# A change to a kernel

A Trainium2 kernel in raw Bass. Each change is traced through the code before it is run; then its result is given, and at the end why.

## The inputs

From the reference program:

~~~python
D_MODEL = 1024
BATCH = 1
SEQ = 1024
DEPTH = 1
HEAD_DIM = 64
D_ATTN = D_MODEL // 2
D_RWKV = D_MODEL - D_ATTN
N_Q_HEADS = D_ATTN // HEAD_DIM
N_KV_HEADS = max(1, N_Q_HEADS // 4)
Q_PER_KV = N_Q_HEADS // N_KV_HEADS
D_KV = N_KV_HEADS * HEAD_DIM
WINDOW = 128
BLOCK = 128
N_BUCKETS = 32
MAX_DISTANCE = 128
N_RWKV_HEADS = D_RWKV // HEAD_DIM
LORA_DECAY = 64
LORA_ICLR = 64
LORA_GATE = 128
RWKV_COLS = 3 * D_RWKV + LORA_DECAY + LORA_ICLR + LORA_GATE
RWKV_SPLITS = (D_RWKV, 2 * D_RWKV, 3 * D_RWKV, 3 * D_RWKV + LORA_DECAY, 3 * D_RWKV + LORA_DECAY + LORA_ICLR)
D_IN = D_ATTN + 2 * D_KV + RWKV_COLS
D_FF = 4 * D_MODEL
CONV_WIDTH = 3
NORM_EPS = 1e-6
GN_EPS = 64e-5
NEG_INF = -1e30
CHUNK = 64
D_MIX = D_MODEL
GLA_W = D_MIX // 2
GLA_HEADS = 4
GLA_DV = GLA_W // GLA_HEADS
GLA_DK = GLA_DV // 2
GLA_QK_W = GLA_HEADS * GLA_DK
GLA_GATE_RANK = 16
GLA_GATE_TAU = 16.0
HGRN_W = D_MIX // 4
HGRN_HEADS = 4
HGRN_DV = HGRN_W // HGRN_HEADS
HGRN_DK = 64
SB_HEADS = 4
def setup_inputs(seed=0):
    out = dict(first_inputs(seed))
    for name, value in second_inputs(seed + 1).items():
        if name != "x":
            out[name + "_2"] = value
    return out
def setup_inputs(seed=0):
    import zlib
    import numpy as np
    out = dict(_drawn_inputs(seed))
    spreads = {}
    factors = {'norm_mix_post': 3.331,
     'norm_ffn_pre': 3.561,
     'norm_ffn_post': 43.399,
     'sinks': 26.303,
     'ln_x_g': 3.662,
     'ln_x_b': 3.699,
     'conv_b': 3.426,
     'b_ada_2': 5.946,
     'w_gla_gate2_2': 3.281,
     'b_gla_gate_2': 8.0,
     'gla_norm_w_2': 72.068,
     'hgrn_norm_w_2': 96.241}
    for name, (base, spread) in spreads.items():
        noise = np.random.default_rng([zlib.crc32(name.encode()), seed]).standard_normal(out[name].shape)
        drawn = base * np.exp(spread * noise) if base else spread * noise
        out[name] = __import__('jax').numpy.asarray(drawn.astype(out[name].dtype))
    for name, factor in factors.items():
        out[name] = (out[name] * factor).astype(out[name].dtype)
    return out
~~~

## The kernel

This version passes the check below. Parts that the changes do not touch are left out, as marked.

~~~python
from contextlib import ExitStack, contextmanager
import numpy as np
import concourse.bass as bass
from concourse import mybir
ACT = mybir.ActivationFunctionType
ALU = mybir.AluOpType
F32 = mybir.dt.float32
F32R = mybir.dt.float32r
U32 = mybir.dt.uint32
AX_X = mybir.AxisListType.X
P = 128
T = 1024
D = 1024
KT = D // P
NB = T // P
# ... lines 16 to 23 left out
G_IN, G_OUT, G_FFN = 0, 20, 36
W_FFN = G_OUT + KT
# ... lines 26 to 30 left out
N_HEAD, N_FILL = 9, 12
N_PRE = N_HEAD + N_TOK2
# ... lines 33 to 39 stand in the diff
G_FILL = G_TOK + N_TOK2
G_OUT2 = G_FILL + N_FILL
# ... lines 42 to 48 left out
SHIFT_ORDER = (4, 5, 6, 7, 0, 1, 2, 3, 12, 8, 9, 10, 11, 13)
G_SHIFT, N_SHIFT = 6, len(SHIFT_ORDER)
# ... lines 51 to 105 left out
class InOrder:
    def __init__(self, eng):
        self.eng, self.busy = eng, False
        self.dma_start, self.snap, self.sem_inc = eng.dma_start, eng.snap, eng.sem_inc
# ... lines 110 to 113 left out
    def wait_ge(self, sem, value):
        self.settle()
        self.eng.wait_ge(sem, value)
# ... lines 117 to 123 left out
    def Fori(self, lo, hi):
        self.settle()
        with self.eng.Fori(lo, hi) as i:
            yield i
            self.settle()
def build(nc, dr, stop=99):
    with ExitStack() as ctx:
        sems = {}
        def S(name):
            if name not in sems:
                sems[name] = ctx.enter_context(nc.semaphore(name))
            return sems[name]
# ... lines 136 to 141 left out
        def later(event, value=0):
            sem, before = LATER[event]
            return S(sem), before + value
        def at(name, shape, unit, dt=F32, off=0):
            return nc.alloc_sbuf_tensor_at(name, shape, dt, offset=BASE + int(unit * UNIT) + off)
        w_raw = at("w_raw", [P, 2, KT, P], 0)
        w_hi = at("w_hi", [P, 2, KT, P], 2, F32R)
        w_lo = at("w_lo", [P, 2, KT, P], 4, F32R)
# ... lines 150 to 223 left out
        scr = at("scr", [P, 2, 2, 4, P], 43)
        v_raw = at("v_raw", [P, 2, KT, P], 46)
        p1 = at("p1", [P, 512], 36)
        w1 = at("w1", [P, 512], 36, off=UNIT // 2)
        cg = [at("cg0", [P, T], 26), at("cg1", [P, T], 37)]
        cv = at("cv", [P, T], 27)
# ... lines 230 to 236 stand in the diff
        f_hi = [x_hi[:, 0:4, 0:512], at("f_hi1", [P, 4, 512], 32, F32R)[:, :, :]]
        f_lo = [x_lo[:, 0:4, 0:512], at("f_lo1", [P, 4, 512], 36, F32R)[:, :, :]]
# ... lines 239 to 283 left out
        ps = ctx.enter_context(nc.psum_tensor("ps", [P, 8, 512], F32))
        def pair(b):
            return ps[:, b:b + 2, :].rearrange("p a b -> p (a b)")
# ... lines 287 to 300 left out
        f_dram = nc.dram_tensor("f_spill", (N_PAIR, P, T), F32).ap()
# ... lines 302 to 310 left out
        def z_banks(n):
# ... lines 312 to 315 left out
            first = ((6, 0, 2), (4, 2, 0))[p][(i - NB) % 3]
# ... lines 317 to 322 left out
        def z_view(n):
            b, banks = SB_STEPS[n // 2][1], z_banks(n)
            return ps[:, banks[0], (b - 4) * P:] if len(banks) == 1 else pair(banks[0])[:, b * P:]
# ... lines 326 to 339 left out
            return ps[:, 5 + h, :]
# ... lines 341 to 347 stand in the diff
            return g if isinstance(g, int) and g < G_IN2 else g - N_PASS * N_STEP - 2
# ... lines 349 to 377 left out
        def _(sp):
            def load(g, u):
                return sp.dma_start(w_raw[:, u, :, :], g.rearrange("o p (k c) -> p (o k) c", c=P))
            for u in range(2):
                load(dr["wall"][u:u + 1], u).then_inc(S(f"w_in{u}"), 16)
            for g in range(2, G_OUT):
                src = g if g < G_SHIFT else G_SHIFT + SHIFT_ORDER[g - G_SHIFT]
                sp.wait_ge(S("w_split"), g - 1)
                load(dr["wall"][src:src + 1], g % 2).then_inc(S(f"w_in{g % 2}"), 16)
            for lo, hi, back in ((G_OUT, G_OUT + KT, 0), (G_OUT + KT, G_FFN, KT)):
                with sp.Fori(lo // 2, hi // 2) as i:
                    for u in range(2):
                        g = sp.snap(2 * i + u - back)
                        src = dr["wall"][bass.ds(g, 1)]
                        sp.wait_ge(S("w_split"), 2 * i + u - 1)
# ... lines 393 to 423 stand in the diff
            for n in range(N_PASS * N_STEP):
# ... lines 425 to 439 stand in the diff
                    for q in range(2):
# ... lines 441 to 448 stand in the diff
                load(dr["wall"][src:src + 1], g % 2).then_inc(S(f"w_in{g % 2}"), 16)
                if g == G_OUT2 + 1:
                    sp.wait_ge(S("stage_out"), 16 * 2 * N_FILL)
                    sp.wait_ge(S("o2_mm"), NB)
                    for k in range(KT):
                        sp.dma_start(gate_of[k], fill_dram[4 + k]).then_inc(S("gate_back"), 16)
        @block.gpsimd
        def _(pool):
            def split(g, u, turn, first=False):
                pool.wait_ge(S(f"w_in{u}"), turn * 16)
                if not first:
                    pool.wait_ge(S("gemm_mm"), g - 1)
                nc.gpsimd.tensor_tensor(w_hi[:, u, :, :], w_raw[:, u, :, :],
                                        sm["one"].unsqueeze(2).to_broadcast([P, KT, P]), ALU.mult).then_inc(S("w_hi_done"), 1)
                pool.wait_ge(S("w_hi_done"), g + 1)
                nc.gpsimd.tensor_tensor(w_lo[:, u, :, :], w_raw[:, u, :, :], w_hi[:, u, :, :].bitcast(F32),
                                        ALU.subtract).then_inc(S("w_split"), 1)
# ... lines 466 to 468 left out
            for u in range(2):
                split(u, u, 1, first=True)
            with pool.Fori(1, G_OUT // 2) as i:
                for u in range(2):
                    split(2 * i + u, u, i + 1)
            pool.wait_ge(S("kkn_done"), 4)
            pool.wait_ge(*landed("rmask_in"))
            for c in range(N_CHUNK):
                if c >= 4:
                    pool.wait_ge(S("u_mm"), c - 3)
                nc.gpsimd.tensor_copy(xx[:, c % 4, :, :, :].rearrange("p x m c -> p (x m) c"),
# ... lines 480 to 492 stand in the diff
                tt_p(scr[:, q, 0, :, :], v_raw[:, q, 0:4, :], v_raw[:, q, 4:8, :], ALU.add).then_inc(later("s_sum")[0], 1)
            def third_sum(p, q, turn):
# ... lines 495 to 560 stand in the diff
            def chunk_end(b):
                if b:
                    pool.wait_ge(S("kh_done"), b)
                nc.gpsimd.tensor_tensor(e_end[:, :, :], c_b(b)[:, :, P - 1:P].to_broadcast([P, 4, P]), c_b(b),
                                        ALU.subtract).then_inc(S("d_done"), 1)
            def distances(b, l):
# ... lines 567 to 573 left out
                tt(e[:, :, :, 0:hw], ref, c_[:, :, :, 0:hw], ALU.subtract).then_inc(S("d_done"), 1)
                tt(e[:, :, :, hw:], c_[:, :, :, hw:], ref, ALU.subtract).then_inc(S("d_done"), 1)
# ... lines 576 to 607 left out
        def _(pe):
# ... lines 609 to 625 left out
            def half_sums(lane, i, j):
                pe.wait_ge(S(f"half_pair_{lane}"), 4 * i + j + 1)
                for t in range(4):
                    last = mm(half_bank(lane, i)[:, t:t + 1], half_pairs(lane, i, j)[:, t * P:(t + 1) * P], par("mean_all"),
                              start=(j == 0 and t == 0), stop=(j == 3), skip_group_check=True)
                last.then_inc(S(f"half_mm_{lane}"), 1)
            def half_spread(lane, i):
                pe.wait_ge(S(f"half_inv_{lane}"), i + 1)
                for t in range(4):
                    last = turned(half_bank(lane, i)[:, t * P:(t + 1) * P],
                                  sm[f"inv_{lane}"][:, t:t + 1].to_broadcast([P, P]), par("ident"))
                last.then_inc(S(f"half_bc_{lane}"), 1)
            def turn(src, b0):
# ... lines 639 to 966 left out
            def up_part(u, b, h, k0=0, k1=KT):
                for k in range(k0, k1):
                    pe.wait_ge(S("x_lo_done"), 16 + 8 * h + k + 1)
                    for w, x in ((w_hi, x_hi), (w_hi, x_lo), (w_lo, x_hi)):
                        last = mm(ps[:, b + h, :], w[:, u, k, :], x[:, k, hc(h)],
                                  start=(k == 0 and w is w_hi and x is x_hi), stop=(k == KT - 1 and w is w_lo),
                                  skip_group_check=True)
                return last
# ... lines 975 to 995 left out
            half_spread("b", 0)
            out_half(1, 4, 3)
            out_half(1, 5)
            half_sums("a", 1, 1)
            out_half(1, 6)
            out_half(1, 7, 0, 4)
            half_sums("a", 1, 2)
            out_half(1, 7, 4)
            pe.wait_ge(S("w_split"), G_FFN + 1)
            pe.wait_ge(S("gemm_evac"), G_FFN)
            pe.wait_ge(S("x_lo_done"), 24)
            up_part(0, 4, 0, 0, 4)
            half_sums("a", 1, 3)
            up_part(0, 4, 0, 4).then_inc(S("gemm_mm"), 1)
            half_spread("a", 1)
# ... lines 1011 to 1035 stand in the diff
            def product(q, i, b, fresh=False, across=None):
                hi, lo = moving[i]
                w1, w2 = (w_hi[:, q, 4 * i:4 * i + 4, :], w_lo[:, q, 4 * i:4 * i + 4, :]) if i < 2 else (slot_hi[i - 2], slot_lo[i - 2])
                for k in range(4):
                    if across is not None:
                        pe.wait_ge(*later("t_lo", across + k + 1))
                    mm(up_bank(q, b), w1[:, k, :], hi[:, k, :], start=(fresh and k == 0), stop=False, skip_group_check=True)
                    mm(up_bank(q, b), w1[:, k, :], lo[:, k, :], start=False, stop=False, skip_group_check=True)
# ... lines 1044 to 1071 stand in the diff
                pe.wait_ge(S("f_lo_done"), n + 1)
                hi, lo = f_part(f_hi, n), f_part(f_lo, n)
                for k in range(2):
                    for d in range(4):
                        mm(down_bank(dg, d), w_hi[:, u, 2 * d + k, :], hi[:, k, :], start=(j == 0 and k == 0), stop=False,
                           skip_group_check=True)
                        mm(down_bank(dg, d), w_hi[:, u, 2 * d + k, :], lo[:, k, :], start=False, stop=False, skip_group_check=True)
                        last = mm(down_bank(dg, d), w_lo[:, u, 2 * d + k, :], hi[:, k, :], start=False,
                                  stop=(j == N_STEP - 1 and k == 1), skip_group_check=True)
                last.then_inc(S("gemm_mm"), 1)
            pe.wait_ge(S("prod"), N_PAIR - 1)
            for n in range(N_STEP):
                down_step(n)
                if n == 8:
                    pe.wait_ge(*later("ada_back", 16))
                    pe.wait_ge(S("prod"), N_PAIR)
# ... lines 1088 to 1353 left out
        def _(eng):
            act = InOrder(eng)
            fn = act.op(nc.scalar.activation)
            def copy(out, in_):
                return fn(out, in_, ACT.Copy)
# ... lines 1359 to 1400 left out
            def attended(b):
                for g in range(2):
                    take(S("av_mm"), b + 1)
                    q = slice(64 * g, 64 * g + 64)
                    dst = proj[q, 0:4, b * P:(b + 1) * P]
# ... lines 1406 to 1543 left out
            def half_square(lane, i, k, src):
# ... lines 1545 to 1547 left out
                fn(half_squares(lane, i, k), src, ACT.Square).then_inc(S(f"half_sq_{lane}"), 1)
# ... lines 1549 to 1551 left out
            def mixed(h, k):
                g = G_OUT + KT * h + k
                act.wait_ge(S("gemm_mm"), g + 1)
                copy(y1[:, k, hc(h)], ps[:, 2 * (g % 2) + h, :]).then_inc(S("gemm_evac"), 1)
# ... lines 1556 to 1564 left out
            def scaled_high(h, k):
                act.wait_ge(S("h_done"), 8 * h + k + 1)
                copy(x_hi[:, k, hc(h)], y1[:, k, hc(h)]).then_inc(S("x_hi_done"), 1)
# ... lines 1568 to 1571 left out
            for i in range(KT):
# ... lines 1573 to 1579 left out
                for k in ((), (), (), (), (0, 1, 2), (3, 4, 5, 6), (7,), ())[i]:
# ... lines 1581 to 1600 stand in the diff
                    act.wait_ge(*later("t_sub", 4 * (t - 1) + k + 1))
                else:
# ... lines 1603 to 1662 stand in the diff
                    act.wait_ge(S("ada_acc"), n + 1)
                    act.dma_start(ada_w[:, :], dr["wada"][bass.ds(part, 1)].rearrange("o p t -> p (o t)")).then_inc(S("load0"), 16)
                slot_high(p + 1, 0, scr[:, 1 - q, 0, :, :])
                slot_high(p + 1, 1, scr[:, 1 - q, 0, :, :])
# ... lines 1667 to 1704 stand in the diff
            def x1_again(h, k):
                act.dma_start(x1_in[h][:, k, :], x1_dram.rearrange("p (k t) -> p k t", t=T)[:, k, hc(h)]).then_inc(S("x1_back"), 16)
            def ffn_square(h, k):
# ... lines 1708 to 1710 left out
                else:
                    act.wait_ge(S("gemm_mm"), G_DOWN + N_STEP * (2 * h + 2))
                    half_square("a", h + 2, k, down_bank(1, k - 4))
            def down_out(h, d):
                copy(f_acc[:, 4 + d, hc(h)], down_bank(1, d)).then_inc(later("down_cp")[0], 1)
# ... lines 1716 to 1724 left out
            def head_evict(h, k):
                g = G_IN2 + N_HEAD * h + k
                c = CHAN_OF[k]
                act.wait_ge(S("gemm_mm"), g + 1)
                out, src = proj2[:, c, hc(h)], ps[:, 2 * (g % 2) + h, :]
                if c in (0, 1):
                    i_ = fn(out, src, ACT.Copy, scale=SCALE)
                else:
                    i_ = fn(out, src, ACT.Silu if c in (2, 3) else ACT.Copy)
# ... lines 1734 to 1747 stand in the diff
                    for k in range(4, KT):
# ... lines 1749 to 1808 left out
            def fb_part(m):
                src = proj2[:, 4 + m, :]
# ... lines 1811 to 1985 left out
            def store(h, k):
                if h and k in y_pool:
                    act.wait_ge(S("res_pool"), KT // 2 + y_pool.index(k) + 1)
                else:
                    act.wait_ge(S("out_done"), KT * h + k + 1 - (len(y_pool) if h and k == KT - 1 else 0))
                act.dma_start(dr["out"][:, k * T + 512 * h:k * T + 512 * h + 512], y2[:, k, hc(h)]).then_inc(S("out_dma"), 16)
# ... lines 1992 to 2007 left out
        def _(eng):
# ... lines 2009 to 2290 left out
            def across_low(t, k):
                dve.wait_ge(*later("t_hi", 4 * t + k + 1))
                tt(t_lo[t][:, k, :], y1[:, k + (4 if t == 3 else 0), hc(1 if t == 2 else 0)],
                   t_hi[t][:, k, :].bitcast(F32), ALU.subtract).then_inc(later("t_lo")[0], 1)
            def across_second(k):
                dve.wait_ge(S("h_done"), 8 + 4 + k + 1)
                tt(y1[:, k, hc(0)], y1[:, 4 + k, hc(1)], y1[:, k, hc(0)], ALU.subtract).then_inc(later("t_sub")[0], 1)
            def across_third(k):
                dve.wait_ge(*later("t_sum", 4))
                tt(y1[:, k, hc(1)], y1[:, 4 + k, hc(1)], y1[:, k, hc(1)], ALU.subtract).then_inc(later("t_sub")[0], 1)
            def taps(dst, src, col):
# ... lines 2302 to 2359 stand in the diff
                    dve.wait_ge(S("load0"), 16 * n + 32)
                    stt(ada_sum[:, :], ada_w[:, :], sm["silu_c"][:, bass.ds(k, 1)], ada_sum[:, :], ALU.mult, ALU.add)\
                        .then_inc(S("ada_acc"), 1)
                c12(p, q)
                c21(p, q)
                gate_taps(p, q)
                val_taps(p, q)
                c11(p + 1, 1 - q)
                gated_product(p, q)
                c22(p + 1, 1 - q)
            dve.sem_inc(S("ada_acc"), 1)
            for gr in range(3):
                if gr:
                    dve.wait_ge(*later("ada_out", 16 * gr))
# ... lines 2374 to 2393 stand in the diff
                vcopy(f_acc[:, 4 * dg + d, hc(h)], down_bank(dg, d)).then_inc(later("down_cp")[0], 1)
# ... lines 2395 to 2400 left out
            def shifted_low(h, k):
                dve.wait_ge(S("x_hi_done"), 32 + 8 * h + k + 1)
                stt(x_lo[:, k, hc(h)], scaled_bank(h, k), sm["ada"][:, k:k + 1], x_hi[:, k, hc(h)].bitcast(F32),
                    ALU.add, ALU.subtract).then_inc(S("x_lo_done"), 1)
# ... lines 2405 to 2681 left out
def kernel(**inputs):
# ... lines 2683 to 2691 left out
    w_in = f["w_in"][0]
# ... lines 2693 to 2707 left out
    wall = np.concatenate([tiles(np.concatenate([w_q, w_rest], 1)), tiles(w_out), np.stack(ffn), tiles(in2),
# ... lines 2709 to 2757 left out
    arrays = dict(
        wall=wall, wada=f["w_ada_2"][0].reshape(KT, P, 3, D).transpose(0, 2, 1, 3).reshape(3 * KT, P, D), cst=cst, rmask=rmask, gmask=gmask, sbmask=sbmask, scan=scan,
# ... lines 2760 to 2762 left out
    dr = {k: nc.dram_tensor(k, v.shape, mybir.dt.from_np(v.dtype), kind="ExternalInput").ap() for k, v in arrays.items()}
    dr["out"] = nc.dram_tensor("out", (P, KT * T), F32, kind="ExternalOutput").ap()
# ... lines 2765 to 2767 left out
~~~

## The check

Each version is built for the chip and then run in the instruction-level simulator with its race detector on. The run must end, and the outputs must be finite and agree with the reference within bounds. A version can fail by a data race, a semaphore race, a deadlock, NaN or inf, wrong values, a read of memory that it has not written, or a refusal by the build. The simulator fills memory that was never written with NaN and refuses most reads of bytes that still belong to an earlier tile.

## Change 1, to the kernel above

~~~diff
--- before.py
+++ after.py
@@ -33,7 +33,7 @@
 IN2_ORDER = ([16] + [14, 15] + [12, 13] + [8, 9] + [10, 11] + list(range(21, 29))
              + [17, 18, 19, 20] + list(range(8)))
 N_PAIR = FFN_GROUPS * GROUP
-UP_ORDER = (2, 3, 0, 1, 2, 3)
+UP_ORDER = (2, 3, 0, 1, 2, 3, 4, 5)
 G_DOWN, N_PASS, N_STEP = G_FFN + len(UP_ORDER), 4, 16
 G_IN2 = G_DOWN + N_PASS * N_STEP
 G_TOK = G_IN2 + 2 * N_HEAD
@@ -230,7 +230,8 @@
         u2 = at("u2", [P, 512], 28, off=UNIT // 2)
         ada_sum = at("ada_sum", [P, T], 29)
         cg_first = at("cg_first", [P, T], 47)
-        cv_first = [at("cv_first0", [P, T], 36), at("cv_first1", [P, T], 44)]
+        cv_first = at("cv_first", [P, T], 36)
+        cg_third = at("cg_third", [P, T], 44)
         f_raw = [at("f_raw0", [P, KT, T], 6)[:, 4:8, 0:512], at("f_raw1", [P, KT, T], 22)[:, 0:4, 512:]]
         f_raw_b, f_hi_b, f_lo_b = (at(name, [P, 4, 512], unit, dt)
                                    for name, unit, dt in (("f_raw_b", 30, F32), ("f_hi_b", 38, F32R), ("f_lo_b", 40, F32R)))
@@ -341,7 +342,7 @@
         def scaled_bank(h, k):
             return ps[:, ((5, 6), (6, 4))[h][k % 2], :]
         def up_bank(q, b):
-            return ps[:, 4 * q + (3, 0, 1, 2)[b], :]
+            return ps[:, 4 * (1 - q) + (3, 0, 1, 2)[b], :]
         def down_bank(dg, d):
             return ps[:, 4 * dg + d, :]
         def evacs(g):
@@ -393,31 +394,33 @@
                         load(src, u).then_inc(S(f"w_in{u}"), 16)
             def gate_in(p):
                 src = W_FFN + 3 * GROUP * (p // GROUP) + 2 * (p % GROUP)
-                load(dr["wall"][src:src + 1], p % 2).then_inc(later(f"a_in{p % 2}")[0], 16)
+                load(dr["wall"][src:src + 1], 1 - p % 2).then_inc(later(f"a_in{1 - p % 2}")[0], 16)
             def val_in(p):
                 src = W_FFN + 3 * GROUP * (p // GROUP) + 2 * (p % GROUP) + 1
-                sp.dma_start(v_raw[:, p % 2, :, :], dr["wall"][src:src + 1].rearrange("o p (k c) -> p (o k) c", c=P))\
-                    .then_inc(later(f"v_in{p % 2}")[0], 16)
+                sp.dma_start(v_raw[:, 1 - p % 2, :, :], dr["wall"][src:src + 1].rearrange("o p (k c) -> p (o k) c", c=P))\
+                    .then_inc(later(f"v_in{1 - p % 2}")[0], 16)
             def store(p):
                 sp.wait_ge(S("prod"), p + 1)
-                sp.dma_start(f_dram[p], cg[p % 2][:, :] if p else cg_first[:, :]).then_inc(later(f"f_out{p % 2}")[0], 16)
+                src = (cg_first, cg[1], cg_third)[p] if p < 3 else cg[p % 2]
+                sp.dma_start(f_dram[p], src[:, :]).then_inc(later(f"f_out{p % 2}")[0], 16)
             for x, tile in enumerate(UP_ORDER):
                 g = G_FFN + x
                 sp.wait_ge(S("w_split"), g - 1)
                 load(dr["wall"][W_FFN + tile:W_FFN + tile + 1], g % 2).then_inc(S(f"w_in{g % 2}"), 16)
                 if x == 3:
                     sp.wait_ge(S("half_pair_a"), 8)
-                    val_in(2)
-            for p in (2, 3):
-                sp.wait_ge(S("w_split"), G_FFN + p + 3)
+                    val_in(3)
+            store(0)
+            for p in (3, 4):
+                sp.wait_ge(S("w_split"), G_FFN + p + 4)
                 gate_in(p)
-            store(0)
             sp.wait_ge(*later("f_out0", 16))
-            val_in(3)
-            for p in range(4, N_PAIR):
-                sp.wait_ge(*later("s_sum", 4 * (p - 3)))
+            val_in(4)
+            store(1)
+            for p in range(5, N_PAIR):
+                sp.wait_ge(*later("s_sum", 4 * (p - 4)))
                 gate_in(p)
-                sp.wait_ge(*later("s_lo", 5 * (p - 3)))
+                sp.wait_ge(*later("s_lo", 5 * (p - 4)))
                 val_in(p)
                 store(p - 3)
             store(N_PAIR - 3)
@@ -425,15 +428,15 @@
                 g, u, h, dg, j = G_DOWN + n, n % 2, n // (2 * N_STEP), n // N_STEP % 2, n % N_STEP
                 src, k0 = W_FFN + 3 * GROUP * (j // 4) + 2 * GROUP + 4 * dg, 2 * (j % 4) * P
                 if n < 2:
-                    sp.wait_ge(*later("s_sum", 4 * (N_PAIR - 3 + n)))
+                    sp.wait_ge(*later("s_sum", 4 * (N_PAIR - 3 - n)))
                 else:
                     sp.wait_ge(S("w_split"), g - 1)
                 sp.dma_start(w_raw[:, u, :, :].rearrange("p (o k) c -> p o (k c)", o=4),
                              dr["wall"][src:src + 4, :, k0:k0 + 2 * P].rearrange("o p c -> p o c")).then_inc(S(f"w_in{u}"), 16)
                 if n < 2:
-                    sp.wait_ge(*later("st_mm", 7 * (N_PAIR - 3) + 2))
+                    sp.wait_ge(*later("st_mm", 7 * (N_PAIR - 4) + 2))
                 elif n < 4:
-                    sp.wait_ge(*later("st_mm", 7 * (N_PAIR - 3) + 4))
+                    sp.wait_ge(*later("st_mm", 7 * (N_PAIR - 4) + 4))
                 else:
                     sp.wait_ge(S("f_lo_done"), n - 1)
                 if n < N_STEP:
@@ -441,8 +444,8 @@
                         sp.wait_ge(*later(f"f_out{q}", 16 * (j + 1)))
                 sp.dma_start(f_part(f_raw, n), f_dram[2 * j:2 * j + 2, :, hc(h)].rearrange("k p t -> p k t"))\
                     .then_inc(later(f"f_in{f_slot(n)}")[0], 16)
-                if n in (1, 3):
-                    store(N_PAIR - 2 + n // 2)
+                if n in (1, 4):
+                    store(N_PAIR - 2 + n // 4)
             for g in range(G_IN2, N_POS):
                 src = WALL_OF[g - G_IN2]
                 sp.wait_ge(S("w_split"), g - 1)
@@ -480,13 +483,20 @@
                                       rmask[:, N_RMASK - RC:].unsqueeze(1).to_broadcast([P, 8, RC])).then_inc(S("xx_id"), 1)
             pool.wait_ge(S("o_mm"), N_CHUNK)
             early = G_TOK + 4
-            with pool.Fori(G_OUT // 2, G_FFN // 2 + 2) as i:
+            with pool.Fori(G_OUT // 2, G_FFN // 2 + 1) as i:
                 for u in range(2):
                     split(2 * i + u, u, i + 1)
+            def up_low(x):
+                pool.wait_ge(S("w_hi_done"), G_FFN + x + 1)
+                nc.gpsimd.tensor_tensor(w_lo[:, x % 2, :, :], w_raw[:, x % 2, :, :], w_hi[:, x % 2, :, :].bitcast(F32),
+                                        ALU.subtract).then_inc(S("w_split"), 1)
             for k in range(0, KT, 2):
                 pool.wait_ge(S("step_done"), k // 2 + 1)
                 nc.gpsimd.tensor_tensor(x1[:, k, hc(1)], x1[:, k, hc(1)], step_m[:, k // 2 % 2, :], ALU.add)\
                     .then_inc(S("res_pool"), 1)
+                if k == 0:
+                    up_low(2)
+            up_low(3)
             tt_p = nc.gpsimd.tensor_tensor
             def first_sum(p, q, turn):
                 pool.wait_ge(*later(f"v_in{q}", 16 * turn))
@@ -495,66 +505,61 @@
                 pool.wait_ge(*later(f"a_in{q}", 16 * turn))
                 tt_p(scr[:, q, 1, :, :], w_raw[:, q, 0:4, :], v_raw[:, q, 0:4, :], ALU.subtract).then_inc(later("s_sum")[0], 1)
             def gate_low(p, q):
-                pool.wait_ge(*later("a_hi", p - 1))
+                pool.wait_ge(*later("a_hi", p - 2))
                 tt_p(w_lo[:, q, :, :], w_raw[:, q, :, :], w_hi[:, q, :, :].bitcast(F32), ALU.subtract).then_inc(later("a_lo")[0], 1)
             def slot_low(p, i, src):
-                pool.wait_ge(*later("s_hi", 5 * p - 9 + i))
+                pool.wait_ge(*later("s_hi", 5 * p - 14 + i))
                 tt_p(slot_lo[i][:, :, :], src, slot_hi[i][:, :, :].bitcast(F32), ALU.subtract).then_inc(later("s_lo")[0], 1)
             def second_sum(p, q):
-                pool.wait_ge(*later("s_lo", 5 * p - 9))
+                pool.wait_ge(*later("s_lo", 5 * p - 14))
                 tt_p(scr[:, q, 0, :, :], scr[:, q, 0, :, :], w_raw[:, q, 0:4, :], ALU.subtract).then_inc(later("s_sum")[0], 1)
             def fourth_sum(p, q):
-                pool.wait_ge(*later("s_lo", 5 * p - 8))
+                pool.wait_ge(*later("s_lo", 5 * p - 13))
                 tt_p(scr[:, q, 0, :, :], w_raw[:, q, 4:8, :], scr[:, q, 0, :, :], ALU.subtract).then_inc(later("s_sum")[0], 1)
+            def seven_weights(p, q, turn):
+                pool.wait_ge(*later("s_lo", 5 * p - 15))
+                first_sum(p, q, turn)
+                third_sum(p, q, turn)
+                gate_low(p, q)
+                slot_low(p, 0, scr[:, q, 0, :, :])
+                second_sum(p, q)
+                slot_low(p, 1, scr[:, q, 0, :, :])
+                fourth_sum(p, q)
+                slot_low(p, 2, scr[:, q, 1, :, :])
+                slot_low(p, 3, scr[:, q, 0, :, :])
+                slot_low(p, 4, v_raw[:, q, 4:8, :])
             def across(k):
                 pool.wait_ge(S("h_done"), 8 + k + 1)
                 tt_p(y1[:, k, hc(0)], y1[:, k, hc(1)], y1[:, k, hc(0)], ALU.subtract).then_inc(later("t_sum")[0], 1)
             def across_fourth(k):
                 pool.wait_ge(*later("t_sub", 4))
                 tt_p(y1[:, 4 + k, hc(0)], y1[:, 4 + k, hc(0)], y1[:, k, hc(0)], ALU.subtract).then_inc(later("t_sum")[0], 1)
-            first_sum(2, 0, 1)
-            slot_low(2, 0, scr[:, 0, 0, :, :])
+            first_sum(3, 0, 1)
+            slot_low(3, 0, scr[:, 0, 0, :, :])
             pool.wait_ge(S("x_lo_done"), 24)
-            for k in range(4):
-                across(k)
-            for u in range(2):
-                split(G_FFN + 4 + u, u, (G_FFN + 4) // 2 + 1)
-            third_sum(2, 0, 1)
-            gate_low(2, 0)
-            second_sum(2, 0)
-            slot_low(2, 1, scr[:, 0, 0, :, :])
-            slot_low(2, 2, scr[:, 0, 1, :, :])
+            for x in (4, 5):
+                up_low(x)
+                for k in (2 * x - 8, 2 * x - 7):
+                    across(k)
+            for x in (6, 7):
+                up_low(x)
+            third_sum(3, 0, 1)
+            second_sum(3, 0)
             for k in range(4):
                 across_fourth(k)
-            fourth_sum(2, 0)
-            slot_low(2, 3, scr[:, 0, 0, :, :])
-            slot_low(2, 4, v_raw[:, 0, 4:8, :])
-            gate_low(3, 1)
-            pool.wait_ge(S("prod"), 2)
-            first_sum(3, 1, 1)
-            third_sum(3, 1, 1)
-            slot_low(3, 0, scr[:, 1, 0, :, :])
-            second_sum(3, 1)
-            slot_low(3, 1, scr[:, 1, 0, :, :])
-            fourth_sum(3, 1)
-            slot_low(3, 2, scr[:, 1, 1, :, :])
-            slot_low(3, 3, scr[:, 1, 0, :, :])
-            slot_low(3, 4, v_raw[:, 1, 4:8, :])
-            with pool.Fori(2, N_PAIR // 2) as i:
+            gate_low(3, 0)
+            slot_low(3, 1, scr[:, 0, 0, :, :])
+            slot_low(3, 2, scr[:, 0, 1, :, :])
+            fourth_sum(3, 0)
+            slot_low(3, 3, scr[:, 0, 0, :, :])
+            slot_low(3, 4, v_raw[:, 0, 4:8, :])
+            pool.wait_ge(*later("f_out0", 32))
+            seven_weights(4, 1, 1)
+            with pool.Fori(2, N_PAIR // 2 - 1) as i:
                 for u in range(2):
-                    p, q = pool.snap(2 * i + u), u
-                    pool.wait_ge(*later("s_lo", 5 * p - 10))
-                    first_sum(p, q, i)
-                    third_sum(p, q, i)
-                    gate_low(p, q)
-                    slot_low(p, 0, scr[:, q, 0, :, :])
-                    second_sum(p, q)
-                    slot_low(p, 1, scr[:, q, 0, :, :])
-                    fourth_sum(p, q)
-                    slot_low(p, 2, scr[:, q, 1, :, :])
-                    slot_low(p, 3, scr[:, q, 0, :, :])
-                    slot_low(p, 4, v_raw[:, q, 4:8, :])
-            pool.wait_ge(*later("st_mm", 7 * (N_PAIR - 3) + 2))
+                    seven_weights(pool.snap(2 * i + 1 + u), u, i)
+            seven_weights(N_PAIR - 1, 0, N_PAIR // 2 - 1)
+            pool.wait_ge(*later("st_mm", 7 * (N_PAIR - 4) + 2))
             with pool.Fori(G_DOWN // 2, early // 2) as i:
                 for u in range(2):
                     split(2 * i + u, u, i + 1)
@@ -1011,25 +1016,27 @@
             pe.wait_ge(S("w_split"), G_FFN + 2)
             up_part(1, 6, 0).then_inc(S("gemm_mm"), 1)
             pe.wait_ge(S("w_split"), G_FFN + 3)
-            up_part(0, 0, 0, 0, 6)
+            up_part(0, 0, 0, 0, 4)
             half_sums("b", 1, 0)
-            up_part(0, 0, 0, 6)
+            up_part(0, 0, 0, 4, 6)
+            half_sums("b", 1, 1)
+            up_part(0, 0, 0, 6, 7)
+            half_sums("b", 1, 2)
+            up_part(0, 0, 0, 7)
+            half_sums("b", 1, 3)
+            half_spread("b", 1)
             pe.wait_ge(S("w_split"), G_FFN + 4)
-            up_part(1, 2, 0, 0, 2)
-            half_sums("b", 1, 1)
-            up_part(1, 2, 0, 2, 4)
-            half_sums("b", 1, 2)
-            up_part(1, 2, 0, 4, 6)
-            half_sums("b", 1, 3)
-            up_part(1, 2, 0, 6)
-            half_spread("b", 1)
-            for k in range(KT):
-                last = [up_part(u, 2 * u, 1, k, k + 1) for u in range(2)]
-            for last_of in last:
-                last_of.then_inc(S("gemm_mm"), 1)
+            up_part(1, 2, 0)
+            up_part(0, 0, 1).then_inc(S("gemm_mm"), 1)
+            up_part(1, 2, 1).then_inc(S("gemm_mm"), 1)
             for u in range(2):
                 pe.wait_ge(S("w_split"), G_FFN + 5 + u)
                 up_part(u, 4 + 2 * u, 1).then_inc(S("gemm_mm"), 1)
+            for u in range(2):
+                pe.wait_ge(S("w_split"), G_FFN + 7 + u)
+                pe.wait_ge(S("gemm_evac"), G_FFN + 1 + u)
+                up_part(u, 2 * u, 0)
+                up_part(u, 2 * u, 1).then_inc(S("gemm_mm"), 1)
             moving = [(x_hi[:, 0:4, hc(0)], x_lo[:, 0:4, hc(0)]), (x_hi[:, 4:8, hc(0)], x_lo[:, 4:8, hc(0)]),
                       (t_hi[0], t_lo[0]), (t_hi[1], t_lo[1]), (t_hi[2], t_lo[2]),
                       (x_hi[:, 4:8, hc(1)], x_lo[:, 4:8, hc(1)]), (t_hi[3], t_lo[3])]
@@ -1044,28 +1051,27 @@
                     last = mm(up_bank(q, b), w2[:, k, :], hi[:, k, :], start=False, stop=(k == 3), skip_group_check=True)
                 last.then_inc(later("st_mm")[0], 1)
             def up_pair(p, q, first=False):
-                pe.wait_ge(*later("a_lo", p - 1))
+                pe.wait_ge(*later("a_lo", p - 2))
                 pe.wait_ge(S("prod"), p - 1)
                 product(q, 0, 0, fresh=True)
                 product(q, 1, 1, fresh=True)
-                pe.wait_ge(*later("s_lo", 5 * p - 9))
+                pe.wait_ge(*later("s_lo", 5 * p - 14))
                 product(q, 2, 2, fresh=True, across=0 if first else None)
-                pe.wait_ge(*later("s_lo", 5 * p - 8))
-                pe.wait_ge(*later("p1_cp", p - 1))
+                pe.wait_ge(*later("s_lo", 5 * p - 13))
+                pe.wait_ge(*later("p1_cp", p - 2))
                 product(q, 3, 0, across=4 if first else None, fresh=False)
-                pe.wait_ge(*later("s_lo", 5 * p - 7))
+                pe.wait_ge(*later("s_lo", 5 * p - 12))
                 product(q, 4, 3, fresh=True, across=8 if first else None)
-                pe.wait_ge(*later("s_lo", 5 * p - 6))
-                pe.wait_ge(*later("st_c", 5 * p - 8))
+                pe.wait_ge(*later("s_lo", 5 * p - 11))
+                pe.wait_ge(*later("st_c", 5 * p - 13))
                 product(q, 5, 2)
-                pe.wait_ge(*later("s_lo", 5 * p - 5))
-                pe.wait_ge(*later("st_c", 5 * p - 7))
+                pe.wait_ge(*later("s_lo", 5 * p - 10))
+                pe.wait_ge(*later("st_c", 5 * p - 12))
                 product(q, 6, 3, across=12 if first else None)
-            up_pair(2, 0, first=True)
-            up_pair(3, 1)
+            up_pair(3, 0, first=True)
             with pe.Fori(2, N_PAIR // 2) as i:
                 for u in range(2):
-                    up_pair(pe.snap(2 * i + u), u)
+                    up_pair(pe.snap(2 * i + u), 1 - u)
             def down_step(n):
                 u, dg, j = n % 2, n // N_STEP % 2, n % N_STEP
                 pe.wait_ge(S("w_split"), G_DOWN + n + 1)
@@ -1581,20 +1587,28 @@
                     scaled_high(0, k)
                 mixed(1, i)
             half_root("a", 1)
+            def up_high(x):
+                act.wait_ge(S(f"w_in{x % 2}"), 16 * ((G_FFN + x) // 2 + 1))
+                act.wait_ge(S("gemm_mm"), G_FFN + x - 1)
+                copy(w_hi[:, x % 2, :, :], w_raw[:, x % 2, :, :]).then_inc(S("w_hi_done"), 1)
+            act.wait_ge(S("w_split"), G_FFN + 2)
+            up_high(2)
             for k in range(KT):
                 x1_square(1, k)
+                if k == 2:
+                    up_high(3)
             half_root("b", 1)
             def slot_high(p, i, src, first=False):
-                act.wait_ge(*later("s_sum", 4 * p - 8 + (1, 3, 2, 4, 2)[i]))
+                act.wait_ge(*later("s_sum", 4 * p - 12 + (1, 3, 2, 4, 2)[i]))
                 if not first:
-                    act.wait_ge(*later("st_mm", 7 * p - 18 + i))
+                    act.wait_ge(*later("st_mm", 7 * p - 25 + i))
                 copy(slot_hi[i][:, :, :], src).then_inc(later("s_hi")[0], 1)
             def gate_high(p, q, turn, first=False):
                 act.wait_ge(*later(f"a_in{q}", 16 * turn))
                 if first:
-                    act.wait_ge(S("gemm_mm"), G_FFN + 3 + p)
+                    act.wait_ge(S("gemm_mm"), G_FFN + 4 + p)
                 else:
-                    act.wait_ge(*later("st_mm", 7 * p - 26))
+                    act.wait_ge(*later("st_mm", 7 * p - 33))
                 copy(w_hi[:, q, :, :], w_raw[:, q, :, :]).then_inc(later("a_hi")[0], 1)
             def across_high(t, k):
                 if t in (1, 2):
@@ -1603,60 +1617,73 @@
                     act.wait_ge(*later("t_sum", (k + 1, 0, 0, 8)[t]))
                 copy(t_hi[t][:, k, :], y1[:, k + (4 if t == 3 else 0), hc(1 if t == 2 else 0)]).then_inc(later("t_hi")[0], 1)
             def first_out(p, q):
-                act.wait_ge(*later("st_mm", 7 * p - 13))
+                act.wait_ge(*later("st_mm", 7 * p - 20))
                 copy(p1[:, :], up_bank(q, 0)).then_inc(later("p1_cp")[0], 1)
             def second_out(p, q):
-                act.wait_ge(*later("st_mm", 7 * p - 10))
+                act.wait_ge(*later("st_mm", 7 * p - 17))
                 copy(u2[:, :], up_bank(q, 0)).then_inc(later("u2_cp")[0], 1)
             def conv_first(dst, src, col):
                 fn(dst[:, :], src, ACT.Identity, bias=par("conv_b")[:, bass.ds(col, 1)],
                    scale=par("conv_w")[:, bass.ds(128 + col, 1)]).then_inc(S("conv_a"), 1)
             def gate_conv(p, q, turn):
-                act.wait_ge(*later(f"f_out{q}", 16 * turn))
-                act.wait_ge(*later("st_c", 5 * p - 6))
-                conv_first(cg[q], pair(4 * q), act.snap(2 * p))
+                act.wait_ge(*later(f"f_out{1 - q}", 16 * turn))
+                act.wait_ge(*later("st_c", 5 * p - 11))
+                conv_first(cg[1 - q], pair(4 - 4 * q), act.snap(2 * p))
             def gate_gelu(p, q):
-                act.wait_ge(S("taps"), p - 1)
-                fn(cg[q][:, :], cg[q][:, :], ACT.Gelu_apprx_tanh).then_inc(S("gelu"), 1)
+                act.wait_ge(S("taps"), p - 2)
+                fn(cg[1 - q][:, :], cg[1 - q][:, :], ACT.Gelu_apprx_tanh).then_inc(S("gelu"), 1)
             def val_conv(p, q):
                 act.wait_ge(S("prod"), p)
-                act.wait_ge(*later("st_c", 5 * p - 5))
-                conv_first(cv, pair(4 * q + 2), act.snap(2 * p + 1))
-            slot_high(2, 0, scr[:, 0, 0, :, :], first=True)
+                act.wait_ge(*later("st_c", 5 * p - 10))
+                conv_first(cv, pair(6 - 4 * q), act.snap(2 * p + 1))
+            slot_high(3, 0, scr[:, 0, 0, :, :], first=True)
             for k in range(KT):
                 scaled_high(1, k)
                 x1_spill(1, k)
-            for k in range(4):
-                across_high(0, k)
+            up_high(4)
             eng.preload_act_table_set("gelu_apprx_tanh_and_others")
             act.wait_ge(S("gemm_mm"), G_FFN + 3)
             conv_first(cg_first, pair(0), 0)
             act.wait_ge(S("x1_out"), 2 * 16 * KT)
+            across_high(0, 0)
+            up_high(5)
+            across_high(0, 1)
             act.wait_ge(S("gemm_mm"), G_FFN + 4)
-            conv_first(cv_first[0], pair(2), 1)
+            conv_first(cv_first, pair(2), 1)
             act.wait_ge(S("gemm_evac"), G_FFN + 1)
             fn(cg_first[:, :], cg_first[:, :], ACT.Gelu_apprx_tanh).then_inc(S("gelu"), 1)
-            gate_high(2, 0, 1, first=True)
+            up_high(6)
+            across_high(0, 2)
+            across_high(0, 3)
+            conv_first(cg[1], pair(4), 2)
+            up_high(7)
+            act.wait_ge(S("gemm_mm"), G_FFN + 6)
+            act.wait_ge(S("prod"), 1)
+            conv_first(cv_first, pair(6), 3)
+            act.wait_ge(S("gemm_evac"), G_FFN + 3)
+            fn(cg[1][:, :], cg[1][:, :], ACT.Gelu_apprx_tanh).then_inc(S("gelu"), 1)
             for k in range(4):
                 across_high(1, k)
-            slot_high(2, 1, scr[:, 0, 0, :, :], first=True)
-            slot_high(2, 2, scr[:, 0, 1, :, :], first=True)
-            act.wait_ge(S("gemm_mm"), G_FFN + 6)
+            slot_high(3, 1, scr[:, 0, 0, :, :], first=True)
+            slot_high(3, 2, scr[:, 0, 1, :, :], first=True)
+            gate_high(3, 0, 1, first=True)
+            conv_first(cg_third, pair(0), 4)
+            slot_high(3, 3, scr[:, 0, 0, :, :], first=True)
+            slot_high(3, 4, v_raw[:, 0, 4:8, :], first=True)
+            act.wait_ge(S("gemm_evac"), G_FFN + 5)
+            fn(cg_third[:, :], cg_third[:, :], ACT.Gelu_apprx_tanh).then_inc(S("gelu"), 1)
+            act.wait_ge(S("gemm_mm"), G_FFN + 8)
+            act.wait_ge(S("prod"), 2)
+            conv_first(cv_first, pair(2), 5)
             for k in range(4):
                 across_high(2, k)
-            act.wait_ge(S("prod"), 1)
-            first_out(2, 0)
-            conv_first(cg[1], pair(4), 2)
-            conv_first(cv_first[1], pair(6), 3)
+            act.wait_ge(S("prod"), 3)
+            first_out(3, 0)
+            gate_high(4, 1, 1, first=True)
             act.wait_ge(*later("t_lo", 12))
             for k in range(4):
                 across_high(3, k)
-            slot_high(2, 3, scr[:, 0, 0, :, :], first=True)
-            slot_high(2, 4, v_raw[:, 0, 4:8, :], first=True)
-            second_out(2, 0)
-            act.wait_ge(S("gemm_evac"), G_FFN + 3)
-            fn(cg[1][:, :], cg[1][:, :], ACT.Gelu_apprx_tanh).then_inc(S("gelu"), 1)
-            gate_high(3, 1, 1, first=True)
+            second_out(3, 0)
             def up_step(p, q, turn, ada=None, last=False):
                 if ada is not None:
                     n, part = ada
@@ -1667,38 +1694,38 @@
                 slot_high(p + 1, 2, scr[:, 1 - q, 1, :, :])
                 slot_high(p + 1, 3, scr[:, 1 - q, 0, :, :])
                 act.wait_ge(*later("t_lo", 16))
-                gate_conv(p, q, turn - 1)
+                gate_conv(p, q, turn - 1 + q)
                 slot_high(p + 1, 4, v_raw[:, 1 - q, 4:8, :])
                 val_conv(p, q)
                 first_out(p + 1, 1 - q)
                 gate_gelu(p, q)
                 if not last:
                     gate_high(p + 2, q, turn)
-                    second_out(p + 1, 1 - q)
+                second_out(p + 1, 1 - q)
             for gr in range(3):
                 with act.Fori(4 * gr, 4 * gr + 4) as i:
                     for u in range(2):
-                        p = act.snap(2 * i + u + 2)
+                        p = act.snap(2 * i + u + 3)
                         up_step(p, u, i + 2, (act.snap(2 * i + u), act.snap(3 * (2 * i + u) - 23 * gr)))
                 act.wait_ge(S("ada_acc"), 8 * gr + 9)
                 act.dma_start(ada_dram[gr], ada_sum[:, :]).then_inc(later("ada_out")[0], 16)
-            with act.Fori(12, N_PAIR // 2 - 2) as i:
+            with act.Fori(12, N_PAIR // 2 - 3) as i:
                 for u in range(2):
-                    up_step(act.snap(2 * i + u + 2), u, i + 2)
-            up_step(N_PAIR - 2, 0, N_PAIR // 2, last=True)
+                    up_step(act.snap(2 * i + u + 3), u, i + 2)
+            up_step(N_PAIR - 3, 0, N_PAIR // 2 - 1)
+            up_step(N_PAIR - 2, 1, N_PAIR // 2 - 1, last=True)
             def f_high(n):
                 act.wait_ge(*later(f"f_in{f_slot(n)}", 16 * (n // 2 if n >= 4 else 1)))
                 if n >= 4:
                     act.wait_ge(S("gemm_mm"), G_DOWN + n - 1)
                 copy(f_part(f_hi, n), f_part(f_raw, n)).then_inc(S("f_hi_done"), 1)
-            second_out(N_PAIR - 1, 1)
             f_high(0)
             f_high(1)
-            gate_conv(N_PAIR - 1, 1, N_PAIR // 2 - 1)
+            gate_conv(N_PAIR - 1, 0, N_PAIR // 2 - 1)
             f_high(2)
-            val_conv(N_PAIR - 1, 1)
+            val_conv(N_PAIR - 1, 0)
             f_high(3)
-            gate_gelu(N_PAIR - 1, 1)
+            gate_gelu(N_PAIR - 1, 0)
             eng.preload_act_table_set("sqrt_and_others")
             act.wait_ge(*later("ada_out", 16 * 3))
             act.dma_start(ada_all[:, :, :], ada_dram.rearrange("o p t -> p o t")).then_inc(later("ada_back")[0], 16)
@@ -1734,14 +1761,13 @@
                 i_.then_inc(S("gemm_evac"), 1)
             for n in range(4, 2 * N_STEP):
                 f_high(n)
+                if n < 4 + 2 * KT:
+                    x1_again((n - 4) // KT, (n - 4) % KT)
                 if n == 20:
                     for k in range(3):
                         ffn_square(0, k)
                 if n == 22:
                     ffn_square(0, 3)
-            for h in range(2):
-                for k in range(KT):
-                    x1_again(h, k)
             for n in range(2 * N_STEP, 4 * N_STEP):
                 f_high(n)
                 if n == 33:
@@ -2302,58 +2328,63 @@
                 stt(dst[:, 1:], src[:, 0:T - 1], par("conv_w")[:, bass.ds(64 + col, 1)], dst[:, 1:], ALU.mult, ALU.add)
                 return stt(dst[:, 2:], src[:, 0:T - 2], par("conv_w")[:, bass.ds(col, 1)], dst[:, 2:], ALU.mult, ALU.add)
             def c11(p, q):
-                dve.wait_ge(*later("p1_cp", p - 1))
-                dve.wait_ge(*later("st_mm", 7 * p - 12))
+                dve.wait_ge(*later("p1_cp", p - 2))
+                dve.wait_ge(*later("st_mm", 7 * p - 19))
                 tt(up_bank(q, 1), p1[:, :], up_bank(q, 1), ALU.add).then_inc(later("st_c")[0], 1)
             def c22(p, q):
-                dve.wait_ge(*later("u2_cp", p - 1))
+                dve.wait_ge(*later("u2_cp", p - 2))
                 tt(w1[:, :], u2[:, :], up_bank(q, 2), ALU.add).then_inc(later("st_c")[0], 1)
-                dve.wait_ge(*later("st_mm", 7 * p - 9))
+                dve.wait_ge(*later("st_mm", 7 * p - 16))
                 tt(up_bank(q, 0), w1[:, :], up_bank(q, 3), ALU.add).then_inc(later("st_c")[0], 1)
             def c12(p, q):
-                dve.wait_ge(*later("st_mm", 7 * p - 8))
+                dve.wait_ge(*later("st_mm", 7 * p - 15))
                 tt(up_bank(q, 2), u2[:, :], up_bank(q, 2), ALU.add).then_inc(later("st_c")[0], 1)
             def c21(p, q):
-                dve.wait_ge(*later("st_mm", 7 * p - 7))
+                dve.wait_ge(*later("st_mm", 7 * p - 14))
                 tt(up_bank(q, 3), u2[:, :], up_bank(q, 3), ALU.add).then_inc(later("st_c")[0], 1)
             def gate_taps(p, q):
                 dve.wait_ge(S("conv_a"), 2 * p + 1)
-                taps(cg[q], pair(4 * q), dve.snap(2 * p)).then_inc(S("taps"), 1)
+                taps(cg[1 - q], pair(4 - 4 * q), dve.snap(2 * p)).then_inc(S("taps"), 1)
             def val_taps(p, q):
                 dve.wait_ge(S("conv_a"), 2 * p + 2)
-                taps(cv, pair(4 * q + 2), dve.snap(2 * p + 1))
+                taps(cv, pair(6 - 4 * q), dve.snap(2 * p + 1))
             def gated_product(p, q):
                 dve.wait_ge(S("gelu"), p + 1)
-                tt(cg[q][:, :], cg[q][:, :], cv[:, :], ALU.mult).then_inc(S("prod"), 1)
+                tt(cg[1 - q][:, :], cg[1 - q][:, :], cv[:, :], ALU.mult).then_inc(S("prod"), 1)
             def f_low(n):
                 dve.wait_ge(S("f_hi_done"), n + 1)
                 tt(f_part(f_lo, n), f_part(f_raw, n), f_part(f_hi, n).bitcast(F32), ALU.subtract).then_inc(S("f_lo_done"), 1)
-            for k in range(4):
-                across_low(0, k)
-            dve.wait_ge(S("conv_a"), 1)
-            taps(cg_first, pair(0), 0).then_inc(S("gemm_evac"), 1)
-            dve.wait_ge(S("conv_a"), 2)
-            taps(cv_first[0], pair(2), 1).then_inc(S("gemm_evac"), 1)
+            def plain_taps(p, gate, dst, src):
+                dve.wait_ge(S("conv_a"), 2 * p + 1 + gate)
+                taps(dst, src, 2 * p + gate).then_inc(S("gemm_evac"), 1)
+            def plain_product(p, dst):
+                dve.wait_ge(S("gelu"), p + 1)
+                tt(dst[:, :], dst[:, :], cv_first[:, :], ALU.mult).then_inc(S("prod"), 1)
+            plain_taps(0, 0, cg_first, pair(0))
+            across_low(0, 0)
+            across_low(0, 1)
+            plain_taps(0, 1, cv_first, pair(2))
+            across_low(0, 2)
+            across_low(0, 3)
+            plain_product(0, cg_first)
             for k in range(4):
                 across_second(k)
-            dve.wait_ge(S("gelu"), 1)
-            tt(cg_first[:, :], cg_first[:, :], cv_first[0][:, :], ALU.mult).then_inc(S("prod"), 1)
+            plain_taps(1, 0, cg[1], pair(4))
+            plain_taps(1, 1, cv_first, pair(6))
+            plain_product(1, cg[1])
             for k in range(4):
                 across_low(1, k)
             for k in range(4):
                 across_third(k)
+            plain_taps(2, 0, cg_third, pair(0))
+            plain_taps(2, 1, cv_first, pair(2))
+            plain_product(2, cg_third)
             for k in range(4):
                 across_low(2, k)
-            c11(2, 0)
-            dve.wait_ge(S("conv_a"), 3)
-            taps(cg[1], pair(4), 2).then_inc(S("gemm_evac"), 1)
+            c11(3, 0)
             for k in range(4):
                 across_low(3, k)
-            c22(2, 0)
-            dve.wait_ge(S("conv_a"), 4)
-            taps(cv_first[1], pair(6), 3).then_inc(S("gemm_evac"), 1)
-            dve.wait_ge(S("gelu"), 2)
-            tt(cg[1][:, :], cg[1][:, :], cv_first[1][:, :], ALU.mult).then_inc(S("prod"), 1)
+            c22(3, 0)
             def up_step(p, q, ada=None):
                 if ada is not None:
                     n, k = ada
@@ -2374,20 +2405,19 @@
                 memset(ada_sum[:, :], 0.0)
                 with dve.Fori(4 * gr, 4 * gr + 4) as i:
                     for u in range(2):
-                        up_step(dve.snap(2 * i + u + 2), u, (dve.snap(2 * i + u), dve.snap(2 * i + u - 8 * gr)))
+                        up_step(dve.snap(2 * i + u + 3), u, (dve.snap(2 * i + u), dve.snap(2 * i + u - 8 * gr)))
             with dve.Fori(12, N_PAIR // 2 - 2) as i:
                 for u in range(2):
-                    up_step(dve.snap(2 * i + u + 2), u)
-            up_step(N_PAIR - 2, 0)
+                    up_step(dve.snap(2 * i + u + 3), u)
             f_low(0)
             f_low(1)
-            c12(N_PAIR - 1, 1)
-            c21(N_PAIR - 1, 1)
-            gate_taps(N_PAIR - 1, 1)
+            c12(N_PAIR - 1, 0)
+            c21(N_PAIR - 1, 0)
+            gate_taps(N_PAIR - 1, 0)
             f_low(2)
-            val_taps(N_PAIR - 1, 1)
+            val_taps(N_PAIR - 1, 0)
             f_low(3)
-            gated_product(N_PAIR - 1, 1)
+            gated_product(N_PAIR - 1, 0)
             def down_out(i, d):
                 h, dg = i // 2, i % 2
                 dve.wait_ge(S("gemm_mm"), G_DOWN + N_STEP * (i + 1))
~~~

### Trace

1. The hunks in order.
 - UP_ORDER grows from 6 to 8 tiles, so G_DOWN goes from G_FFN+6 to G_FFN+8 (36+8 = 44), still even.
 - `cv_first` becomes one buffer at unit 36; `cg_third` takes unit 44. `up_bank` swaps halves.
 - SP: gate_in/val_in parity flips, `store` picks three sources, p starts at 3, and the tail thresholds change.
 - Pool: the split loop shortens to G_FFN//2+1, `up_low(2..7)` is added, and seven_weights covers p = 4..N_PAIR-1.
 - PE: tile order changes, up_part runs for x = 6 and 7, up_pair starts at 3.
 - ACT: up_high(2..7), new offsets, x1_again interleaved with f_high.
 - DVE: plain_taps and plain_product for p = 0..2, offsets shifted.

2. Constants. `G_FFN = 36`. Streamed pairs run 3..N_PAIR-1. The ada loops cover 24 pairs, so ACT p = 3..26; Fori(12, N_PAIR//2-3) suggests N_PAIR = 32 (4*D_MODEL/128). Then i = 12 gives p = 27, 28; then up_step(29, 0) and up_step(30, 1, last), then tail 31. DVE Fori(12, 14) gives i = 12, 13, p = 27..30, then tail 31. These match. PE: up_pair(3,0), then i = 2..15 gives p = 4..31 with q = 1-u: p = 4 gives 1, p = 31 gives 0. Consistent.

3. Pool split coverage. The last trip of Fori(10, 19) gives g = 36, 37. up_low x = 2..7 gives w_split 38..44. ACT up_high(x) raises w_hi_done by one each after `w_split >= G_FFN+2`, which orders ACT's increments after Pool's. up_low waits w_hi_done >= 36+x+1, exact. Later split(G_DOWN=44) waits w_hi_done >= 45, with 44 before it. Its w_in turn is i+1 = 23: w_in0 loads are g = 0,2,..,44, 23 loads, as gate loads use a_in. The counts close.

4. up_high(x) waits `gemm_mm >= G_FFN+x-1`. For x = 2 that is 37, meaning tile 0's matmul, which read w_hi[0], is done. up_low(2) overwrites w_lo[0] after w_hi_done 39, transitively safe. The w_in wait is 16*((36+2)//2+1) = 320, i.e. 20 loads: g = 0..38 even is 20. SP overwrites w_raw for g once w_split >= g-1, meaning tile g-2's low is done. Closed.

5. PE x order: the tiles are 2,3,0,1,2,3,4,5. x = 0,1 do half 0 of tiles 2,3 in banks 4,5 and 6,7. x = 2,3 do banks 0..3; gemm_mm 39, 40. x = 4,5 do half 1 of tiles 2,3, giving 41, 42. x = 6,7 do banks 0..3 after gemm_evac 37, 38, giving 43, 44. ACT reads pair(0) at gemm_mm 39, pair(2) at 40. Pair(4) conv_first for tile 2 needs gemm_mm 41: ACT's up_high(7) before it waits gemm_mm >= 36+7-1 = 42. Closed. Pair(6) waits 42. gate_high(3) waits G_FFN+4+3 = 43, so conv_first(cg_third, pair(0)) is covered. Pair(2) for tile 5 waits 44.

6. Does up_part(0,0,1) wait correctly? It waits x_lo_done 16+8+k+1; half b of the FFN norm produces it from half_spread("b", 1), now issued before. up_part(1,2,0) before that needs only half 0. Closed.

7. Is there an early cycle? up_high(3) sits after x1_square k = 2 and waits gemm_mm >= 38, which PE gives at up_part(1,6,0), before half_sums("b",1,0). up_high(2) waits gemm_mm 37. PE's half_sums("b",1,j) need squares from k up to 7, issued after. PE's wait `w_split >= G_FFN+3` needs up_low(2), which sits in Pool after the k = 0 residual, and `step_done >= 1`. x1_square(1,0) needs res_pool and comes after up_high(2), which depends on nothing in Pool beyond split 37. up_low(3) follows all four residuals; PE needs it (w_split 40) after half_spread. Closed.

8. Loading. SP at x = 3 waits w_split 38 (up_low needs split g 37: w_split >= g-1 = 38 means 38 tiles, g 0..37, done); tile 39 overwrites w_raw[1]. Then val_in(3) into v_raw[0] after half_pair_a 8. x = 4 waits w_split 39, up_low(2). x = 7 waits 42. Then store(0) waits prod 1. PE w_split 43, 44 come from up_low(6), up_low(7). up_low(6) needs up_high(6), gemm_mm 41 and w_in load x = 6. SP's gate_in(3) waits w_split 42+... = G_FFN+3+4 = 43 (low of x = 6), writes w_raw[0]. gate_in(4) waits 44, w_raw[1]. Right.

9. ACT order against DVE and Pool. ACT: x1_spill, up_high(4) (gemm_mm 39), conv cg_first, across_high(0,0) which waits t_sum 1: Pool up_low(4) then across(0), across(1). Then up_high(5) (gemm_mm 40), across_high(0,1), conv cv_first, wait gemm_evac 37, gelu, up_high(6) (gemm_mm 41), across_high(0,2) needing t_sum 3, after Pool up_low(5) and across(2). up_low(5) needs up_high(5), earlier. Then pair(4), with up_high(6) giving gemm_mm 41. PE tile x = 4 needs w_split 41 from up_low(4). DVE: taps(0,0), across_low(0,0..1), taps(0,1), across_low(0,2..3), product 0, across_second, taps pair(4). No cycle. across_second(k) waits only h_done 8+4+k+1 and writes y1[k,hc(0)], which across_high(0) reads and across_low(0) reads; DVE precedes in order, t_lo[0] for all k done by then, and these waited t_hi. Closed.

10. Pool next: up_low(6), up_low(7), third_sum(3) (a_in0 16), second_sum waiting s_lo 5*3-14 = 1, slot 0 low gave 1. Then across_fourth waits t_sub 4; gate_low waits a_hi 1; ACT gate_high follows slot_high(3,1), (3,2). s_sum offsets: slot_high waits 4*3-12+(1,3,2,4,2) = 1,3,2,4,2. Pool order first, third, second, fourth gives 1,2,3,4. Good. slot_low(3,1) waits s_hi 2, exact. across_high(1,k) before them is gated on t_sub from DVE across_second. across_high(3) waits t_sum 8, from across_fourth, which writes y1[4+k,hc(0)] and waits t_sub 4. ACT slot_high(3,3) needs s_sum 4, Pool fourth_sum waits s_lo 2, and slot_low(3,1) precedes. No cycle.

11. Does prod wait in PE hold? up_pair(3,0) waits `prod >= 2`, up_bank(0) = banks 4..7, read by pair 1's taps. product 0's st_mm then goes on. ACT prod 3 before first_out(3,0): DVE product 2 needs gelu 3, already issued; across_high(2,k) precede it and need t_sub 8, across_third, which waits t_sum 4 and comes before taps(2,·) on DVE. Its input y1[4+k,hc(1)] is untouched. PE up_pair(4,1) waits prod 3, banks 0..3, pair 2. Good.

12. Buffers at unit 36: is `cv_first` overlapping p1 and w1 (unit 36)? p1 is written by first_out(3) after prod 3, when cv_first's last read is done. w1 follows on DVE. f_lo1 at 36 is tail only. `cv_first` reuse for pair 1 waits prod 1, for pair 2 waits prod 2. cg[1] at 37 is written for pair 1; cg_third at 44.

13. Does cg_third at unit 44 collide with scr (43) or v_raw (46)? UNIT's value follows from w_raw: [P,2,KT,P] F32 = 8192 B in two units, so 4 KiB. scr is [P,2,2,4,P] = 8192 B + 8192 B = 2*2*4*128*4 = 8192 B, hence units 43..44. scr[:, q] is 4096 B: q = 0 occupies unit 43, q = 1 occupies unit 44. v_raw is units 46, 47, with q = 1 at 47, where cg_first lies. So scr[1] aliases cg_third, and v_raw[1] aliases cg_first.
 - v_raw[1] is written by val_in(4), after f_out0 >= 16, store(0) landed. Closed.
 - scr[1] is written by seven_weights(4,1,1) after `f_out0 >= 32`, which needs store(0) and store(2) landed.

14. Does store(2) get issued before that wait matters? SP: val_in(4), store(1) waits prod 2, then p = 5: wait s_sum 4*(5-4) = 4, gate_in(5) into w_raw[0], wait s_lo 5, val_in(5), store(2). All s_sum 4 and s_lo 5 come from pair 3 on Pool before the f_out0 wait. gate_in(5) overwrites w_raw[0]: gate_low(3) must be done. On Pool it precedes fourth_sum(3), and s_sum 4 is fourth_sum's increment; the four s_sum completions do not by themselves name gate_low. Pool reads and writes on each core go in order, and slot_high/slot_low dependencies add a_lo ordering only by queue. ACT's gate_high(3) read of w_raw[0] precedes a_hi, which gate_low waited on. In the loop the order first, third, gate_low, slot_low, second likewise puts gate_low before fourth_sum. Closed with the FIFO that the Trainium skill's PSUM page states for GpSimdE.

15. f_out semaphores: f_out0 collects stores 0, 2, 4, ...; a wait 32 with store(4) issued later needs prod 5, which cannot exist before Pool passes. gate_conv(p,q,turn-1+q): p = 3, q = 0, turn 2 gives f_out1 >= 16, store(1) of cg[1]. p = 4, q = 1 gives f_out0 >= 32: cg[0] unused before. p = 5 (turn 3, q = 0) gives f_out1 >= 32, store 3. p = 6, q = 1 gives 48: stores 0, 2, 4. Right. Tail p = 31: turn 15 gives f_out1 >= 240, stores 1..29, which is 15. Good. up_step(29,0,15) gives 224, up_step(30,1,15) gives 240, stores 0..28 = 15.
 - cg[0] at unit 26 and v_raw are apart.

16. ACT gate_high(p+2, q, turn): p = 3 gives gate_high(5,0,2), a_in0 32, second load. gate_high(4,1,1). p = 29 gives (31,0,15): a_in0 loads 3..31 odd = 15. Good. Threshold st_mm 7*5-33 = 2: pair 3's products 0 and 1 done. slot_high(4,i): 7*4-25+i = 3+i. Good. Pool Fori(2,15): i = 2, u = 0, p = 5, q = 0, turn 2; i = 14, u = 1, p = 30, q = 1, turn 14; a_in1 has 4..30 even = 14. Then 31 with turn 15. Good. The PE tail pairs all get weights.

17. SP tail. n = 0 waits s_sum 4*(29) = 116 = all 29 pairs, so w_raw[0] (pair 31) is free; n = 1 waits 112 = pair 30, w_raw[1]. f_part raw waits st_mm 7*28+2 = 198, pair 31's product 1, with 28 pairs before. Good. Store: store(29) after the p loop, n = 1 store(30), n = 4 store(31). In n = 4, 4//4 = 1. Before it n = 4 waits w_split g-1 and f_lo_done 3; PE's down_step needs w_split G_DOWN + n + 1 and f_lo_done n+1. Its wait w_split 47 requires Pool split(46) which waits gemm_mm 45, i.e. down_step(0), gated by prod 31. DVE gives 31. Fine.
 - ACT f_high(4) waits gemm_mm 47, unaffected.

18. x1_again moved among f_high(4..19). It writes x1_in[h], whose placement is left out; x1_dram was landed long before. For n = 4 the old position was after f_high(31). x1_in could overlap something live until then, but its address is not printed, and ffn_square at n = 20 does not read it.

19. Other aliases: `f_raw1` unit 22, f_raw_b 30, f_hi_b 38, f_lo_b 40 are unchanged. The tail p1_cp and u2_cp for p = 31: up_step(30, last) now calls second_out(31,0) unconditionally; DVE c22(31) sits in up_step(30). Matched. DVE gate_taps(31) waits conv_a >= 63: 6 from pairs 0..2 and 56 from 3..30, then 63. gate_gelu(p) waits taps p-2: pair 3 gives 1. Good. Evac counts: 6 plain_taps increments give gemm_evac G_FFN+6, whereas before there were 4 on 6 tiles; `evacs(g)` maps g >= G_IN2 by g - N_PASS*N_STEP - 2, and G_IN2 moves up by 2: the old base was 36+4 = G_IN2-66 = 106-66 = 40; now 108-66 = 42 = 36+6. Consistent.

20. cg[1] (unit 37) written by conv_first pair 1 early: in the old code this came after about the same point, following gemm_mm G_FFN+6 and across_high(2). Now it is earlier, while across products t_hi/t_lo are being filled; those tiles' units are not printed. Likewise cg_third at 44 replaces cv_first1 there. Old cv_first1 was written after scr[0] use, same unit.

21. Forecast. Every printed counter closes for first, middle and last trips. The riskiest new access is Pool's scr[1] over cg_third, closed by `pool.wait_ge(*later("f_out0", 32))`. The residual doubt is x1_again's earlier loads and unprinted placements. A pass is expected.

Verdict before the run: it passes the check (chance of passing: 75 in 100).

### Result

The version passed the check. It also gave the right result on a Trainium2 chip.

## Why change 1 passed

A near version failed with a semaphore race:

~~~text
SemaphoreRace: Activation (I-14524) increments semaphore 123:w_hi_done from 38 to 39 and is not ordered after Pool (I-983)'s wait for it >= 38, which can be met by Pool (I-979) (incremented it to 38) and also by this update: on hardware the wait may pass after either.
~~~

From that version to this one:

~~~diff
--- before.py
+++ after.py
@@ -1592,4 +1592,5 @@
                 act.wait_ge(S("gemm_mm"), G_FFN + x - 1)
                 copy(w_hi[:, x % 2, :, :], w_raw[:, x % 2, :, :]).then_inc(S("w_hi_done"), 1)
+            act.wait_ge(S("w_split"), G_FFN + 2)
             up_high(2)
             for k in range(KT):
~~~

The change moves the high-part copies of tiles g = 38 to 41 from Pool's `split` to ACT's `up_high`, which also makes those of the new tiles 42 and 43, so two engines now increment `w_hi_done`. At the handover Pool's `split` for g = 37 raises the count to 38, and `pool.wait_ge(S("w_hi_done"), g + 1)` waits for 38.

`up_high(2)` raises it from 38 to 39. Its own waits do not order it after that Pool wait. `w_in0 >= 320` needs the load of g = 38, issued at `w_split` 37. `gemm_mm >= 37` needs PE's g = 36 tile, which also needs only `w_split` 37.

`act.wait_ge(S("w_split"), G_FFN + 2)` closes the gap. `w_split` reaches 38 only when the g = 37 subtraction completes, and that subtraction follows the wait for 38.

The near version lacks just this line. Its message names these instructions: ACT's increment 38 to 39, Pool's wait for 38, and Pool's increment to 38. The rule behind the message: where one engine's increment meets a wait, another engine's later increment that could also meet it must be ordered after that wait or after the increments that the wait counted.

Later handovers hold because `up_high(x)` stays in ACT's order, while `up_low(x)` waits for G_FFN + x + 1. `up_high(3)` waits for `gemm_mm` 38 and for `w_in1`, whose load of g = 39 is issued at `w_split` 38, so neither orders it after `up_low(2)`'s wait for 39. The increments to 39 and to 40 both come from ACT in its own order, and the passing run accepts this.

The trace in hindsight. Step 3 decided it: it cites `w_split >= G_FFN+2` as the handover order. At the later handovers one in-order engine, ACT, makes all the increments, so `up_high(3)` cannot stand in for `up_high(2)`.

False steps:
- Step 3, "up_low x = 2..7 gives w_split 38..44": the count is already 38, so these six give 39..44.
- Step 5, "up_high(7) before it": `conv_first(cg[1], pair(4), 2)` precedes `up_high(7)`. `up_high(6)`'s wait for 41 covers it, as step 9 says.
- Step 5, "half 0 of tiles 2,3 in banks 4,5 and 6,7": half 0 goes to banks 4 and 6 only; banks 5 and 7 take half 1 at x = 4, 5.
- Step 13, "8192 B + 8192 B": scr is 8192 B in all, 4096 B for each q, as the product in the same sentence gives.
- Step 20, "scr[0] use, same unit": scr[0] is unit 43, while cv_first1 was unit 44, which is scr[1].

Steps 18 and 20 rested on unprinted placements. The passing run settles their doubts for the checker.

To carry over. When increments of a counting semaphore move from one engine to another, check that the new engine's first increment is ordered after the old engine's last wait on that count, or after the increments which that wait counted, not only after its data inputs are ready.
